# A change to a kernel

A Trainium2 kernel in Tile for eight cores. Each change is traced through the code before it is run; then its result is given, and at the end why.

## The inputs

From the reference program:

~~~python
D_MODEL = 1024
BATCH = 1
SEQ = 256
DEPTH = 2
GRID_W = 64
CTX_LEN = 256
N_MIXERS = 2
N_HYENA = (DEPTH + N_MIXERS - 1) // N_MIXERS
N_MLSTM = DEPTH // N_MIXERS
N_SUB = 3
N_MOD = 3 * N_SUB
D_FF = 2816
NORM_EPS = 1e-6
POS_BASE = 10000.0
HY_ORDER = 2
HY_SHORT = 3
HY_EMB = 33
HY_BANDS = (HY_EMB - 1) // 2
HY_FILT_HIDDEN = 64
HY_DECAY_SLOW = -math.log(1e-2) / 1.5
HY_DECAY_FAST = -math.log(1e-2) / 0.3
ML_INNER = 2 * D_MODEL
ML_HEADS = 4
ML_HEAD_DIM = ML_INNER // ML_HEADS
ML_QKV_BLOCK = 4
ML_CONV = 3
ML_CHUNK = 64
ML_NORM_EPS = 1e-5
ML_FGATE_BIAS_LO = 3.0
ML_FGATE_BIAS_HI = 6.0
kernel_name = 'hyena_mlstm_macaron_dit'
~~~

The reference program's inputs, by name, type and shape, before any split over the cores:

~~~text
x: bfloat16 [1, 256, 1024]
c: bfloat16 [1, 1024]
ctx: bfloat16 [1, 256, 1024]
c_ctx: bfloat16 [1024]
ada_w: bfloat16 [2, 1024, 9216]
ada_b: bfloat16 [2, 9216]
norm_g: bfloat16 [2, 3, 1024]
final_g: bfloat16 [1024]
ffn_w_in: bfloat16 [2, 2, 1024, 5632]
ffn_w_out: bfloat16 [2, 2, 2816, 1024]
hy_w_in: bfloat16 [1, 1024, 3072]
hy_b_in: bfloat16 [1, 3072]
hy_conv_w: bfloat16 [1, 3, 3072]
hy_conv_b: bfloat16 [1, 3072]
hy_f_w1: bfloat16 [1, 33, 64]
hy_f_b1: bfloat16 [1, 64]
hy_f_w2: bfloat16 [1, 64, 64]
hy_f_b2: bfloat16 [1, 64]
hy_f_w3: bfloat16 [1, 64, 4096]
hy_f_b3: bfloat16 [1, 4096]
hy_f_freq: bfloat16 [1, 2, 64]
hy_log_decay: bfloat16 [1, 2, 2, 1024]
hy_skip: bfloat16 [1, 2, 1024]
hy_w_out: bfloat16 [1, 1024, 1024]
hy_b_out: bfloat16 [1, 1024]
ml_w_up: bfloat16 [1, 1024, 4096]
ml_conv_w: bfloat16 [1, 3, 2048]
ml_conv_b: bfloat16 [1, 2048]
ml_w_q: bfloat16 [1, 512, 4, 4]
ml_w_k: bfloat16 [1, 512, 4, 4]
ml_w_v: bfloat16 [1, 512, 4, 4]
ml_w_gate: bfloat16 [1, 6144, 16]
ml_b_gate: bfloat16 [1, 16]
ml_norm_g: bfloat16 [1, 2048]
ml_skip: bfloat16 [1, 2048]
ml_w_down: bfloat16 [1, 2048, 1024]
~~~

## The kernel

This version passes the check below. Parts that the changes do not touch are left out, as marked.

~~~python
import math
import numpy as np
import ml_dtypes
from concourse import mybir
import concourse.bass as bass
ACT = mybir.ActivationFunctionType
ALU = mybir.AluOpType
AX = mybir.AxisListType
ET = mybir.EngineType
BF = mybir.dt.bfloat16
F32 = mybir.dt.float32
A8 = ("core_a", "core_b", "hbm")
A4 = ("core_a", "core_b")
RG = [list(range(8))]
def input_shard_spec():
    return {
# ... lines 17 to 29 left out
        "ml_conv_b": (None, A4),
        "ml_norm_g": (None, A4),
        "ml_skip": (None, A4),
# ... lines 33 to 39 stand in the diff
    d, n = 1024, 256
    quarter = d // 4
    omega = 1.0 / (10000.0 ** (np.arange(quarter, dtype=np.float64) / quarter))
# ... lines 43 to 47 left out
    emb = np.concatenate([np.broadcast_to(re[:, None], (rows, 64, d // 2)),
                          np.broadcast_to(ce[None], (rows, 64, d // 2))], -1).reshape(n, d)
    t["pos"] = np.concatenate([emb.T, np.tile(np.eye(128), (8, 1))], 1).astype(np.float32)
    tt = np.arange(n, dtype=np.float64)
# ... lines 52 to 57 stand in the diff
    th = 2 * math.pi * np.outer(tt, f) / 512
    C = np.cos(th)
    S = np.sin(th)
    ny = (-1.0) ** tt
    SI = -S.copy()
    SI[:, 0] = ny
    dft = np.concatenate([C, SI], 1)
# ... lines 65 to 77 left out
    for half in range(2):
# ... lines 79 to 83 left out
    sel = np.zeros((32, 2, 34), np.float32)
# ... lines 85 to 90 left out
    s2 = np.zeros((2, 258), np.float32)
    s2[0, 0:128] = 1
    s2[1, 128:256] = 1
# ... lines 94 to 100 stand in the diff
    nc = tc.nc
    V, SC, PE, GP, SP = nc.vector, nc.scalar, nc.tensor, nc.gpsimd, nc.sync
    T = {k: nc.inline_tensor(v, name="tbl_" + k) for k, v in _tables().items()}
    pid = nc.partition_id(engines=[ET.SP, ET.DVE])
    head = pid // 2
    half = pid % 2
    SYNC = mybir.DependencyInfo(mybir.DependencyClass.Sync, mybir.DependencyReason.DATA)
    MS = {ET.PE, ET.SP, ET.Activation, ET.DVE}
    with tc.manual_schedule(engines=MS), tc.sbuf_pool(name="const", bufs=1) as cp, tc.sbuf_pool(name="work", bufs=2) as wk, \
# ... lines 110 to 117 stand in the diff
            return pt.tile(shape, dt, name=name, tag="tr")
        clk = {"t": 0.0, "last": None, "bytes": 0.0}
        def mm(out, lhsT, rhs, start, stop, n):
# ... lines 121 to 127 stand in the diff
            for _ in range(min(n, len(pending))):
                if pending[0][2] and pending[0][2] not in passed:
                    return
                key, fn, _ = pending.pop(0)
                clk["bytes"] += max(SIZE.get(key, 0.27), 0.1)
                d = fn()
                if inst is not None:
                    tc.add_manual_dep(d.ins, inst.ins.name, SYNC, reason="pace")
# ... lines 136 to 139 left out
        def load(key, out, in_, after=None):
            pending.append((key, lambda: dma(out, in_, SIZE.get(key, 0.27), 1.1), after))
        recent = []
        def dma(out, in_, size=0.0, limit=None):
            d = SP.dma_start(out=out, in_=in_)
            if limit:
                tot = size
                for q, n in reversed(recent):
                    tot += n
                    if tot > limit:
                        tc.add_manual_dep(d.ins, q.ins.name, SYNC, reason="depth")
                        break
            recent.append((d, size))
            return d
        cs = ct([128, 2], BF, "cs")
        ada = [ct([128, 9216], BF, "ada")] * 2
        idb = ct([128, 128], BF, "idb")
        vp = ct([67, 128], BF, "vp")
        xs = ct([128, 2, 2, 128], BF, "xs")
        posid = ct([128, 384], F32, "posid")
        posr = posid[:, 0:256]
        idf = posid[:, 256:384]
        wi = [ct([128, 2, 8, 352], BF, "wi%d" % i) for i in range(2)] * 2
        wo = [ct([128, 3, 1024], BF, "wo%d" % i) for i in range(2)] * 2
# ... lines 164 to 166 left out
        fv = ct([64, 4], BF, "fv")
        feats = ct([33, 256], F32, "feats")
# ... lines 169 to 181 stand in the diff
        msk = ct([128, 2, 256], BF, "msk")
        sel = ct([32, 2, 34], F32, "sel")
        s2 = ct([2, 258], F32, "s2")
        bgi = ct([2, 1], BF, "bgi")
        bgf = ct([34, 1], BF, "bgf")
# ... lines 187 to 199 stand in the diff
        dma(fv[:, 2:4], ins["hy_f_freq"][0].rearrange("o k -> k o"))
        dma(xs[:, 1], ins["ctx"][0].rearrange("(i p) f -> p i f", p=128))
        dma(fw2b[:], ins["hy_f_w2"][0])
# ... lines 203 to 217 left out
        for g in range(2):
            for h in range(2):
                load("wi0", *q_wi(0, g, h))
            if g == 0:
                load("fl", w3[0:64], ins["hy_f_w3"][0].rearrange("k (j n) -> k j n", n=1024)[:, :, sl])
                load("fl", w3[64:65], ins["hy_f_b3"].rearrange("o (j n) -> o j n", n=1024)[:, :, sl])
        q_wo(0)
# ... lines 225 to 231 stand in the diff
        load("vp", vp[28:31, :], ins["hy_b_in"].rearrange("o (j n) -> (o j) n", n=1024)[:, sl])
        load("vp", vp[31:34, :], ins["hy_conv_b"].rearrange("o (j n) -> (o j) n", n=1024)[:, sl])
        load("vp", vp[34:43, :], ins["hy_conv_w"].rearrange("o w (j n) -> (o w j) n", n=1024)[:, sl])
        load("vp", vp[43:55, :], ins["ml_conv_w"].rearrange("o w (t n) -> (o w t) n", n=128))
        load("vp", vp[55:59, :], ins["ml_conv_b"].rearrange("o (t n) -> (o t) n", n=128))
        load("vp", vp[59:63, :], ins["ml_norm_g"].rearrange("o (t n) -> (o t) n", n=128))
        load("vp", vp[63:67, :], ins["ml_skip"].rearrange("o (t n) -> (o t) n", n=128))
# ... lines 239 to 245 stand in the diff
        q_ffn(1)
        for j in range(9):
            load("ada1", ada[1][:, 1024 * j:1024 + 1024 * j], ins["ada_w"][1][:, 1024 * j:1024 + 1024 * j], "m0")
        q_ffn(2)
        load("mlc", bdm[:], T["bdm"][:].rearrange("p (a b) -> p a b", b=4))
        for i, nm in enumerate(("ml_w_q", "ml_w_k", "ml_w_v")):
# ... lines 252 to 258 left out
        load("mlc", bgi[:], bg[:, 0, bass.ds(head, 1)])
        load("mlc", bgf[32:34, :], bg[:, 1, bass.ds(head, 1)])
        usrc = ins["ml_w_up"][0].rearrange("(k p) n -> p k n", p=128)
# ... lines 262 to 268 stand in the diff
        mhalf = ct([128, 2], F32, "mhalf")
        V.memset(mhalf[:], -0.5)
        def xchg(stream, parts):
            outs_ = [p[0] for p in parts]
            with tc.collective(replica_groups=RG, shared_outs=outs_, sems=len(parts), stream=stream) as cc:
                incs = []
                for s, (o, i, kw) in zip(cc.sems, parts):
                    incs.append(cc.remote_dma_broadcast_einops(o, i, remote_sem=s, **kw))
                for s, inc, (o, i, kw) in zip(cc.sems, incs, parts):
                    cc.wait_inc(s, inc, acquire=[o])
        def copy_any(i, out, in_):
            if i % 2:
                return SC.copy(out=out, in_=in_)
            return V.tensor_copy(out=out, in_=in_)
# ... lines 283 to 289 stand in the diff
            return vt2[:, r:r + n]
        def ada_send(l, c0, n, key):
            need(key)
            p = mm_ps("adap")
            pv = p[:, 0:n * 16].rearrange("p (n s c) -> p n s c", s=8, c=2)
# ... lines 295 to 317 left out
        CI = {"L": 0, "C": 1}
        hs = {}
        G = {}
# ... lines 321 to 369 stand in the diff
            def gv(f, g):
# ... lines 371 to 377 stand in the diff
                M = 128 if f < 2 else 96
                pp = [pre[f], gv(f, 1)] if first else [gv(f, 0), gv(f, 1)]
# ... lines 380 to 413 stand in the diff
            fvf = ct([64, 4], F32, "fvf")
            V.tensor_copy(out=fvf[:], in_=fv[:])
# ... lines 416 to 424 left out
            for layer in range(2):
# ... lines 426 to 436 left out
                if layer == 0:
                    h1 = ct([64, 256], F32, "h1f")
                    SC.activation(h1[:], w[:], ACT.Sin)
                    cur, wgt = h1, w2f
                else:
# ... lines 442 to 449 stand in the diff
                V.tensor_tensor(out=hk[:, t].rearrange("p a n -> p (a n)"), in0=p[:], in1=hc["wins"][t][:], op=ALU.mult)
            for o in range(2):
# ... lines 452 to 454 left out
            ks = ct([128, 2, 2, 2, 128], BF, "ks")
# ... lines 456 to 493 left out
            dgh = ct([128, 3, 3, 128], BF, "dgh")
# ... lines 495 to 497 left out
            cbn = ct([128, 2], F32, "cbn")
            V.tensor_tensor(out=cbn[:], in0=vcol(31, 2), in1=nrm[:], op=ALU.mult)
# ... lines 500 to 509 stand in the diff
            rs = rstd(nm, sr)
            xp = wt([128, 3, 258], BF, "hxp" + nm)
            GP.memset(xp[:, :, 0:1], 0.0)
            GP.memset(xp[:, :, 257:258], 0.0)
            bt = wt([128, 3], F32, "hbt" + nm)
# ... lines 515 to 547 left out
            for o in range(2):
# ... lines 549 to 576 left out
                py = mm_ps("py")
# ... lines 578 to 581 left out
                zn = wt([128, 256], BF, "zn" + nm)
                V.tensor_tensor(out=zn[:], in0=a[:], in1=xo[:, o], op=ALU.mult)
                z = zn[:]
            zg = wt([128, 8, 256], BF, "rv" + nm)
            xchg(nm, [(zg[:], z, dict(repeat="R p f -> S p R f"))])
            ensure("m0c")
# ... lines 588 to 593 stand in the diff
                mm(po[:, 0:256], hwo[:, k, :], zg[:, k, :], k == 0, k == 7, 256)
            h2 = wt([128, 256], F32, "h" + nm)
# ... lines 596 to 601 stand in the diff
            for i in range(3):
                for t in range(4):
                    V.tensor_tensor(bd[:, i, t], wqr[:, i, t].unsqueeze(1).to_broadcast([128, 32, 4]), bdm[:], op=ALU.mult)
            dgm = ct([128, 4, 3, 128], BF, "dgm")
# ... lines 606 to 608 left out
            xm = ct([128, 4, 2, 258], BF, "xm", "hwi")
# ... lines 610 to 626 left out
            for hf in range(2):
                V.tensor_scalar(out=gw[:, :, :, hf, :], in0=gp[:, 0:128].rearrange("p (a di h) -> p a h di", a=8, h=4), scalar1=0.5, scalar2=None, op0=ALU.mult)
            bgif = ct([2, 1], F32, "bgif")
# ... lines 630 to 645 stand in the diff
            def up(t):
                p = ps_[t] = mm_ps("xm")
                for k in range(8):
                    mm(p[:, 0:257], wup[:, 0, k, 128 * t:128 * t + 128], ev[:, k, 0:257], k == 0, k == 7, 257)
            def evac(t):
                p = ps_[t]
                bt = wt([128, 1], F32, "mbt" + nm)
                V.tensor_copy(out=bt[:], in_=p[:, 256:257])
                t1 = wt([128, 256], BF, "t1" + nm)
                V.tensor_tensor(out=t1[:], in0=p[:, 0:256], in1=rb[:], op=ALU.mult)
                SC.activation(xm[:, t, b, 1:257], t1[:], ACT.Identity, bias=bt[:])
            def conv(t):
                q = mm_ps("mcv")
                for w in range(3):
                    mm(q[:, 0:256], dgm[:, t, w, :], xm[:, t, b, w:w + 256], w == 0, w == 2, 256)
                SC.activation(xc[:, t, 256 * b:256 * b + 256], q[:, 0:256], ACT.Silu, bias=vcol(55 + t))
            up(0)
            up(1)
            rb = ml["rb" + nm] = bcast(nm, rs)
            evac(0)
            evac(1)
            yield 0
            up(2)
            evac(2)
            conv(0)
            yield 0
            up(3)
            evac(3)
# ... lines 674 to 681 stand in the diff
                yield from gen
            ensure("m0a" if nm == "L" else "hC")
            pq = payload(nm, G["gs00"], G["m0a"][:, 0, c:c + 1])
            yield 0.9
            yield from ffn(nm, 0, *pq, lambda: (ensure("m0b"), G["g00"][:, c:c + 1])[1])
            pq = payload(nm, G["gs01"], G["m0b"][:, 1, c:c + 1])
# ... lines 688 to 690 left out
            pq = payload(nm, G["gs02"], G["m0c"][:, 1, c:c + 1])
# ... lines 692 to 700 left out
        done = set()
        def background():
# ... lines 703 to 766 left out
            yield ("at", 65.0)
            yield from ml_prep()
# ... lines 769 to 777 stand in the diff
                del gens[n], ready[n]
                return
            ready[n] = y[1] if isinstance(y, tuple) else clk["t"] + y
            pump(None, 1000)
        def ensure(ev):
            while ev not in done:
                advance("B")
        advance("B")
# ... lines 786 to 911 stand in the diff
        V.bn_aggr(out=mv[:], in_=st6[:])
        ve = ct([128, 1], F32, "ve")
# ... lines 914 to 967 stand in the diff
~~~

## The check

Each version is built for the chip and then run in the instruction-level simulator with its race detector on. The run must end, and the outputs must be finite and agree with the reference within bounds. A version can fail by a data race, a semaphore race, a deadlock, NaN or inf, wrong values, a read of memory that it has not written, or a refusal by the build. The simulator fills memory that was never written with NaN and refuses most reads of bytes that still belong to an earlier tile. Tile gives a tile its slot at its first write; tiles of one tag take their slots in the order in which the code first writes them, while other ready work may be reordered; a deadlock over slots is found when the kernel is built.

## Change 1, to the kernel above

~~~diff
--- before.py
+++ after.py
@@ -33,7 +33,7 @@
         "ml_w_q": (None, A4, None, None),
         "ml_w_k": (None, A4, None, None),
         "ml_w_v": (None, A4, None, None),
-        "ml_w_down": (None, None, A8),
+        "ml_w_down": (None, A4, None),
     }
 def _tables():
     t = {}
@@ -52,6 +52,7 @@
     tn = tt / (n - 1)
     bands = np.linspace(1e-4, 15, 16)
     ang = (2 * math.pi / n) * tt[:, None] * bands[None]
+    t["idb"] = np.eye(128)
     t["feats"] = np.ascontiguousarray(np.concatenate([tn[:, None], np.cos(ang), -np.sin(ang)], -1).T).astype(np.float32)
     t["ntn"] = np.ascontiguousarray(-tn.reshape(2, 128).T).astype(np.float32)
     f = np.arange(256, dtype=np.float64)
@@ -94,7 +95,7 @@
     s2[0, 256] = 1
     s2[1, 257] = 1
     t["s2"] = s2
-    for k in ("dft", "kdft", "idft", "bdm", "msk"):
+    for k in ("dft", "kdft", "idft", "bdm", "idb", "msk"):
         t[k] = np.ascontiguousarray(t[k]).astype(ml_dtypes.bfloat16)
     return t
 def kernel(tc, ins, outs):
@@ -110,8 +111,14 @@
             tc.psum_pool(name="ps", bufs=6) as ps, tc.psum_pool(name="pt", bufs=2) as pt:
         def ct(shape, dt, name, tag=None):
             return cp.tile(shape, dt, name=name, tag=tag or name)
+        ONE = ("ev", "rv", "sb", "zg", "hi", "hx", "fa", "fr", "fw", "ks", "wi", "ss", "sr", "pa", "pb", "pc", "pd",
+               "za", "zn", "zt", "hb", "yf", "sq", "SD", "gs", "gr", "gf", "gi", "gl", "hf", "fo")
         def wt(shape, dt, name, bufs=None, tag=None):
-            return wk.tile(shape, dt, name=name, tag=tag or name, bufs=bufs or (1 if (tag or name)[:2] in ("ev", "rv", "sb", "zg", "hi", "hx", "fa", "fr", "fw", "ks", "wi", "ss", "sr", "pa", "pb", "pc", "pd", "za", "zn", "zt", "hb", "yf", "sq") else 2))
+            if tag is None:
+                tag = name
+                if name[-1] in "PQ" and name[:-1] != "h":
+                    tag = name[:-1] + {"P": "L", "Q": "C"}[name[-1]]
+            return wk.tile(shape, dt, name=name, tag=tag, bufs=bufs or (1 if tag[:2] in ONE else 2))
         def mm_ps(name="mm"):
             return ps.tile([128, 512], F32, name=name, tag="mm")
         def tr_ps(shape, dt, name="tr"):
@@ -121,7 +128,7 @@
             clk["last"] = PE.matmul(out, lhsT, rhs, start=start, stop=stop)
             clk["t"] += max(n, 60) / 2100.0 + 0.003
         SIZE = {"wi0": 0.36, "wi1": 0.36, "wi2": 0.36, "wi3": 0.36, "fl": 0.05, "vp": 0.03, "mlc": 0.05,
-                "hwi": 0.5, "hwo": 0.5, "wdn": 1.0, "wup": 0.52}
+                "hwi": 0.5, "hwo": 0.5, "wdn": 0.27, "wup": 0.52}
         pending = []
         passed = set()
         def pump(inst, n=1):
@@ -169,13 +176,14 @@
         ntn = ct([128, 2], F32, "ntn")
         w3 = ct([65, 4, 128], BF, "w3")
         dcy = ct([128, 4, 128], BF, "dcy")
-        dft = ct([128, 2, 512], BF, "dft")
+        hyA = ct([128, 4096], BF, "hyA")
+        dft = hyA[:, 0:1024].rearrange("p (a b) -> p a b", a=2)
         kdft = ct([128, 2, 384], BF, "kdft")
-        idft = ct([128, 4, 256], BF, "idft")
+        idft = hyA[:, 1024:2048].rearrange("p (a b) -> p a b", a=4)
         hwi = ct([128, 3, 8, 128], BF, "hwi")
         hwo = ct([128, 8, 128], BF, "hwo")
         wup = ada[0][:, 0:8192].rearrange("p (a k n) -> p a k n", a=2, k=8)
-        wdn = ct([128, 16, 128], BF, "wdn")
+        wdn = hyA[:].rearrange("p (a b) -> p a b", a=4)
         bdm = ct([128, 32, 4], BF, "bdm")
         wqr = ct([128, 3, 4, 4], BF, "wqr")
         wgl = ct([128, 3, 4, 16], BF, "wgl")
@@ -187,13 +195,14 @@
         sl = bass.ds(pid * 128, 128)
         dma(cs[:, 0:1], ins["c"].rearrange("o k -> k o"))
         dma(cs[:, 1:2], ins["c_ctx"][:].unsqueeze(1))
+        dma(idb[:], T["idb"][:])
+        dma(xs[:, 0], ins["x"][0].rearrange("(i p) f -> p i f", p=128))
         dma(ada[0][:, 0:2048], ins["ada_w"][0][:, 0:2048])
+        dma(vp[18:24, :], ins["norm_g"].rearrange("l s n -> (l s) n"))
+        dma(vp[0:18, :], ins["ada_b"].rearrange("l (j n) -> (l j) n", n=1024)[:, sl])
+        dma(posid[:], T["pos"][sl, :])
         dma(dcy[:], ins["hy_log_decay"][0].rearrange("a b n -> (a b) n").unsqueeze(0).to_broadcast([128, 4, 128]))
         dma(ntn[:], T["ntn"][:])
-        dma(xs[:, 0], ins["x"][0].rearrange("(i p) f -> p i f", p=128))
-        dma(posid[:], T["pos"][sl, :])
-        dma(vp[18:24, :], ins["norm_g"].rearrange("l s n -> (l s) n"))
-        dma(vp[0:18, :], ins["ada_b"].rearrange("l (j n) -> (l j) n", n=1024)[:, sl])
         dma(fw1b[:], ins["hy_f_w1"][0])
         dma(feats[:], T["feats"][:])
         dma(fv[:, 0:1], ins["hy_f_b1"].rearrange("o k -> k o"))
@@ -225,7 +234,7 @@
         for j in range(2, 5):
             load("ada0a", ada[0][:, 1024 * j:1024 + 1024 * j], ins["ada_w"][0][:, 1024 * j:1024 + 1024 * j])
         load("kdft", kdft[:], T["kdft"][:].rearrange("p (a b) -> p a b", a=2))
-        load("dft", dft[:], T["dft"][:].rearrange("p (a b) -> p a b", a=2))
+        load("dft", dft, T["dft"][:].rearrange("p (a b) -> p a b", a=2))
         load("vp", vp[24:25, :], ins["final_g"][:].unsqueeze(0))
         load("vp", vp[25:26, :], ins["hy_b_out"][:, :])
         load("vp", vp[26:28, :], ins["hy_skip"][0])
@@ -239,7 +248,7 @@
         hsrc = ins["hy_w_in"][0].rearrange("(k p) n -> p k n", p=128)
         for j in range(3):
             load("hwi", hwi[:, j], hsrc[:, :, bass.ds(pid * 128 + 1024 * j, 128)])
-        load("idft", idft[:], T["idft"][:].rearrange("p (a b) -> p a b", a=4))
+        load("idft", idft, T["idft"][:].rearrange("p (a b) -> p a b", a=4))
         for j in range(5, 9):
             load("ada0b", ada[0][:, 1024 * j:1024 + 1024 * j], ins["ada_w"][0][:, 1024 * j:1024 + 1024 * j])
         load("hwo", hwo[:], ins["hy_w_out"][0].rearrange("(k p) n -> p k n", p=128))
@@ -262,7 +271,8 @@
         for j in range(2):
             for h in range(2):
                 load("wup", wup[:, j, 4 * h:4 * h + 4], usrc[:, 4 * h:4 * h + 4, bass.ds(head * 512 + 2048 * j, 512)], "m1")
-        load("wdn", wdn[:], ins["ml_w_down"][0].rearrange("(k p) n -> p k n", p=128))
+        for j in range(4):
+            load("wdn", wdn[:, j], ins["ml_w_down"][0][128 * j:128 * j + 128], "hyC")
         q_ffn(3)
         onesb = ct([128, 1], BF, "onesb")
         V.memset(onesb[:], 1.0)
@@ -283,7 +293,6 @@
         silc = ct([128, 2], BF, "silc")
         SC.activation(silc[:], onesb[:].to_broadcast([128, 2]), ACT.Silu)
         SC.activation(silc[:], cs[:], ACT.Silu)
-        V.tensor_copy(out=idb[:], in_=idf)
         vt = ct([128, 67], F32, "vt")
         vt2 = ct([128, 67], F32, "vt2")
         def vcol(r, n=1):
@@ -321,49 +330,55 @@
         def payload(nm, gs, shift):
             h = hs[nm]
             c = CI[nm]
-            pl = wt([128, 258], BF, "pl" + nm)
-            V.tensor_scalar(out=pl[:, 0:256], in0=h[:], scalar1=gs[:, c:c + 1], scalar2=None, op0=ALU.mult)
-            V.tensor_copy(out=pl[:, 256:258], in_=shift.to_broadcast([128, 2]))
-            sq = wt([128, 256], BF, "sq" + nm)
+            n = h.shape[1]
+            pl = wt([128, n + 2], BF, "pl" + nm)
+            V.tensor_scalar(out=pl[:, 0:n], in0=h[:], scalar1=gs[:, c:c + 1], scalar2=None, op0=ALU.mult)
+            V.tensor_copy(out=pl[:, n:n + 2], in_=shift.to_broadcast([128, 2]))
+            ev = wt([128, 8, n + 2], BF, "ev" + nm)
+            xchg(nm, [(ev[:], pl[:], dict(repeat="R p f -> S p R f"))])
+            sq = wt([128, n], BF, "sq" + nm)
             SC.activation(sq[:], h[:], ACT.Square)
-            return pl, sq
-        def send(nm, pl, sq):
+            return ev, sq
+        def send(nm, sq):
+            nt = sq.shape[1] // 128
             sp = tr_ps([128, 2], F32, "ssp")
-            for i in range(2):
+            for i in range(nt):
                 mm(sp[:, i:i + 1], sq[:, 128 * i:128 * i + 128], onesb[:], True, True, 1)
-            ss = wt([128, 2], F32, "ss" + nm)
-            V.tensor_copy(out=ss[:], in_=sp[:])
-            ev = wt([128, 8, 258], BF, "ev" + nm)
-            sr = wt([128, 8, 2], F32, "sr" + nm)
-            xchg(nm, [(ev[:], pl[:], dict(repeat="R p f -> S p R f")),
-                      (sr[:], ss[:], dict(repeat="R p i -> S p R i"))])
-            return ev, sr
+            ss = wt([128, nt], F32, "ss" + nm)
+            V.tensor_copy(out=ss[:], in_=sp[:, 0:nt])
+            sr = wt([128, 8, nt], F32, "sr" + nm)
+            xchg(nm + "s", [(sr[:], ss[:], dict(repeat="R p i -> S p R i"))])
+            return sr
         def rstd(nm, sr):
-            xx = wt([128, 2], F32, "xx" + nm)
+            nt = sr.shape[2]
+            xx = wt([128, nt], F32, "xx" + nm)
             V.tensor_reduce(out=xx[:], in_=sr[:].rearrange("p r i -> p i r"), axis=AX.X, op=ALU.add)
             V.tensor_scalar(out=xx[:], in0=xx[:], scalar1=1.0 / 1024, scalar2=1e-6, op0=ALU.mult, op1=ALU.add)
-            rs = wt([128, 2], F32, "rs" + nm)
-            GP.tensor_tensor(rs[:], xx[:], mhalf[:], op=ALU.pow)
+            rs = wt([128, nt], F32, "rs" + nm)
+            GP.tensor_tensor(rs[:], xx[:], mhalf[:, 0:nt], op=ALU.pow)
             return rs
         def bcast(nm, rs):
+            nt = rs.shape[1]
             bp = tr_ps([128, 256], F32, "bp")
-            for i in range(2):
+            for i in range(nt):
                 mm(bp[:, 128 * i:128 * i + 128], rs[:, i:i + 1].to_broadcast([128, 128]), idf, True, True, 512)
-            rb = wt([128, 256], F32, "rb" + nm)
-            SC.copy(out=rb[:], in_=bp[:])
+            rb = wt([128, 128 * nt], F32, "rb" + nm)
+            SC.copy(out=rb[:], in_=bp[:, 0:128 * nt])
             return rb
         def reduce_update(nm, rv, gate):
+            n = rv.shape[2]
             sp = mm_ps("sum")
             for r in range(8):
-                mm(sp[:, 0:256], idb[:], rv[:, r, :], r == 0, r == 7, 256)
-            h2 = wt([128, 256], F32, "h" + nm)
-            V.scalar_tensor_tensor(out=h2[:], in0=sp[:, 0:256], scalar=gate, in1=hs[nm][:], op0=ALU.mult, op1=ALU.add)
+                mm(sp[:, 0:n], idb[:], rv[:, r, :], r == 0, r == 7, n)
+            h2 = wt([128, n], F32, "h" + nm)
+            V.scalar_tensor_tensor(out=h2[:], in0=sp[:, 0:n], scalar=gate, in1=hs[nm][:], op0=ALU.mult, op1=ALU.add)
             hs[nm] = h2
-        def ffn(nm, i, pl, sq, gate):
-            ev, sr = send(nm, pl, sq)
-            yield 3.0
+        def ffn(nm, i, ev, sq, gate):
+            n = ev.shape[2] - 2
+            sr = send(nm, sq)
+            yield 2.3 if n == 256 else 1.6
             need("wi%d" % i)
-            hid = wt([128, 3, 256], BF, "hid" + nm)
+            hid = wt([128, 3, n], BF, "hid" + nm)
             rs = rstd(nm, sr)
             rb = None
             first = i == 0 and nm == "L"
@@ -371,7 +386,7 @@
                 M = 128 if f < 2 else 96
                 p = mm_ps("gv")
                 for k in range(8):
-                    mm(p[0:M, 0:257], wi[i][:, g, k, 128 * f:128 * f + M], ev[:, k, 0:257], k == 0, k == 7, 257)
+                    mm(p[0:M, 0:n + 1], wi[i][:, g, k, 128 * f:128 * f + M], ev[:, k, 0:n + 1], k == 0, k == 7, n + 1)
                 return p
             pre = [gv(f, 0) for f in range(3)] if first else None
             for f in range(3):
@@ -380,34 +395,37 @@
                 if f == 0:
                     rb = bcast(nm, rs)
                 bb = wt([128, 2], F32, "bb" + nm)
-                t1 = wt([128, 256], BF, "t1" + nm)
-                t2 = wt([128, 256], BF, "t2" + nm)
-                sg = wt([128, 256], BF, "sg" + nm)
-                V.tensor_copy(out=bb[0:M, 0:1], in_=pp[0][0:M, 256:257])
-                V.tensor_tensor(out=t1[0:M], in0=pp[0][0:M, 0:256], in1=rb[0:M], op=ALU.mult)
+                t1 = wt([128, n], BF, "t1" + nm)
+                t2 = wt([128, n], BF, "t2" + nm)
+                sg = wt([128, n], BF, "sg" + nm)
+                V.tensor_copy(out=bb[0:M, 0:1], in_=pp[0][0:M, n:n + 1])
+                V.tensor_tensor(out=t1[0:M], in0=pp[0][0:M, 0:n], in1=rb[0:M], op=ALU.mult)
                 SC.activation(sg[0:M], t1[0:M], ACT.Silu, bias=bb[0:M, 0:1])
-                V.tensor_copy(out=bb[0:M, 1:2], in_=pp[1][0:M, 256:257])
-                V.tensor_tensor(out=t2[0:M], in0=pp[1][0:M, 0:256], in1=rb[0:M], op=ALU.mult)
+                V.tensor_copy(out=bb[0:M, 1:2], in_=pp[1][0:M, n:n + 1])
+                V.tensor_tensor(out=t2[0:M], in0=pp[1][0:M, 0:n], in1=rb[0:M], op=ALU.mult)
                 V.scalar_tensor_tensor(out=hid[0:M, f, :], in0=t2[0:M], scalar=bb[0:M, 1:2], in1=sg[0:M], op0=ALU.add, op1=ALU.mult)
                 yield 0
             need("wo%d" % i)
-            sb = wt([128, 8, 256], BF, "sb" + nm)
-            ob = [mm_ps("wo") for _ in range(4)]
+            sb = wt([128, 8, n], BF, "sb" + nm)
+            per = 512 // n
+            nb = 8 // per
+            ob = [mm_ps("wo") for _ in range(nb)]
             def wmm(m, f):
                 M = 128 if f < 2 else 96
-                mm(ob[m // 2][:, 256 * (m % 2):256 * (m % 2) + 256], wo[i][0:M, f, 128 * m:128 * m + 128], hid[0:M, f, :], f == 0, f == 2, 256)
-            for b in range(4):
+                mm(ob[m // per][:, n * (m % per):n * (m % per) + n], wo[i][0:M, f, 128 * m:128 * m + 128], hid[0:M, f, :], f == 0, f == 2, n)
+            for b in range(nb):
                 for f in range(2):
-                    wmm(2 * b, f)
-            for b in range(4):
-                wmm(2 * b, 2)
-                for f in range(3):
-                    wmm(2 * b + 1, f)
-                copy_any(b, sb[:, 2 * b:2 * b + 2, :], ob[b][:].rearrange("p (a b) -> p a b", a=2))
+                    wmm(per * b, f)
+            for b in range(nb):
+                wmm(per * b, 2)
+                for j in range(1, per):
+                    for f in range(3):
+                        wmm(per * b + j, f)
+                copy_any(b, sb[:, per * b:per * b + per, :], ob[b][:].rearrange("p (a b) -> p a b", a=per))
             passed.add("%s%d" % (nm, i))
-            rv = wt([128, 8, 256], BF, "rv" + nm)
+            rv = wt([128, 8, n], BF, "rv" + nm)
             xchg(nm, [(rv[:], sb[:], dict(rearrange="R p S f -> S p R f"))])
-            yield 3.2
+            yield 3.0 if n == 256 else 2.2
             reduce_update(nm, rv, gate())
         hc = {}
         def filters():
@@ -442,8 +460,8 @@
                     SC.activation(h2a[0:64, :], w[:], ACT.Sin)
                 yield 2.5
             need("kdft")
-            hk = ct([128, 2, 4, 128], BF, "hk")
-            hsq = ct([128, 2, 4, 128], BF, "hsq")
+            hk = hyA[:, 2048:3072].rearrange("p (a b c) -> p a b c", a=2, b=4)
+            hsq = hyA[:, 3072:4096].rearrange("p (a b c) -> p a b c", a=2, b=4)
             for t in range(2):
                 p = mm_ps("flt3")
                 mm(p[:], h2a[:, 128 * t:128 * t + 128], w3[:].rearrange("k j n -> k (j n)"), True, True, 512)
@@ -500,10 +518,10 @@
             skp = ct([128, 2], F32, "skp")
             V.tensor_tensor(out=skp[:], in0=vcol(26, 2), in1=inv[:], op=ALU.mult)
             hc.update(dgh=dgh, cbn=cbn, skp=skp)
-        def hyena(nm, pl, sq):
+        def hyena(nm, ev, sq):
             c = CI[nm]
-            ev, sr = send(nm, pl, sq)
-            yield 3.0
+            sr = send(nm, sq)
+            yield 2.3
             ensure("hy")
             need("hwi")
             kf, nrm, dgh, cbn, skp = (hc[k] for k in ("kf", "nrm", "dgh", "cbn", "skp"))
@@ -588,6 +606,7 @@
             hb = wt([128, 256], F32, "hb" + nm)
             SC.activation(hb[:], hs[nm][:], ACT.Identity, bias=G["gb1"][:, c:c + 1])
             yield 2.9
+            passed.add("hy" + nm)
             need("hwo")
             po = mm_ps("hout")
             for k in range(8):
@@ -596,6 +615,11 @@
             V.scalar_tensor_tensor(out=h2[:], in0=po[:, 0:256], scalar=G["g01"][:, c:c + 1], in1=hb[:], op0=ALU.mult, op1=ALU.add)
             hs[nm] = h2
         ml = {}
+        xc = ct([128, 4, 512], BF, "xc")
+        kk = ct([128, 4, 512], BF, "kk")
+        vv = ct([128, 4, 512], BF, "vv")
+        qq = ct([128, 4, 128], BF, "qq")
+        MM = ct([2, 2, 512], F32, "MM")
         def ml_prep():
             need("mlc")
             bd = ct([128, 3, 4, 32, 4], BF, "bd")
@@ -630,16 +654,21 @@
             V.tensor_copy(out=bgif[:], in_=bgi[:])
             bgff = ct([34, 1], F32, "bgff")
             V.tensor_copy(out=bgff[32:34, :], in_=bgf[32:34, :])
-            xc = ct([128, 4, 512], BF, "xc")
-            ml.update(bdf=bdf, gw=gw, dgm=dgm, xm=xm, xc=xc, bgif=bgif, bgff=bgff)
-        def ml_stream(nm, pl, sq):
+            fc = ct([2, 512], F32, "fc", "e1")
+            gg = ct([2, 512], F32, "gg", "hwo")
+            one2 = ct([2, 256], F32, "one2", "h1f")
+            V.memset(one2[:], 1.0)
+            ml.update(fc=fc, gg=gg, one2=one2)
+            ml.update(bdf=bdf, gw=gw, dgm=dgm, xm=xm, bgif=bgif, bgff=bgff)
+        def ml_stream(nm, ev, sq):
             c = CI[nm]
             b = 1 - c
-            ev, sr = send(nm, pl, sq)
-            yield 3.0
+            sr = send(nm, sq)
+            yield 2.3
             ensure("ml")
             need("wup")
-            xm, xc, dgm = ml["xm"], ml["xc"], ml["dgm"]
+            xm, dgm, bdf = ml["xm"], ml["dgm"], ml["bdf"]
+            gwf = ml["gw"][:].rearrange("p a h f d -> p a (h f d)")
             rs = rstd(nm, sr)
             ml["ev" + nm] = ev
             ps_ = {}
@@ -674,8 +703,84 @@
             conv(1)
             yield 0
             conv(2)
-            yield 0.5
+            yield 0.7
             conv(3)
+            if nm == "L":
+                uo = ct([128, 8, 129], BF, "uo", "dgh")
+                V.tensor_copy(out=uo[:, :, 0:128], in_=ev[:, :, bass.ds(half * 128, 128)])
+                V.tensor_copy(out=uo[:, :, 128:129], in_=ev[:, :, 256:257])
+                ro = ct([128, 128], F32, "ro")
+                V.tensor_copy(out=ro[:], in_=rb[:, bass.ds(half * 128, 128)])
+            yield 0.7
+            gps = mm_ps("gates")
+            for t in range(4):
+                mm(gps[0:32, 0:256], gwf[:, t], xc[:, t, 256 * b:256 * b + 256], t == 0, False, 256)
+                mm(gps[0:32, 0:256], gwf[:, 4 + t], xm[:, t, b, 1:257], False, t == 3, 256)
+            gsn = wt([32, 256], F32, "gsn" + nm, tag="yf" + nm)
+            V.tensor_copy(out=gsn[:], in_=gps[0:32, 0:256])
+            grv = wt([32, 256], F32, "grv" + nm, tag="hb" + nm)
+            xchg("A", [(grv[:], gsn[:], dict(rearrange="R (S g) f -> S (R g) f"))])
+            if nm == "L":
+                xco = ct([128, 4, 128], BF, "xco")
+                V.tensor_copy(out=xco[:], in_=xc[:, :, bass.ds(half * 128 + 256, 128)])
+                sx = ct([128, 4, 128], BF, "sx")
+                sz = ct([128, 4, 128], BF, "sz")
+                for t in range(4):
+                    p = mm_ps("pzz")
+                    for k in range(8):
+                        mm(p[:, 0:129], wup[:, 1, k, 128 * t:128 * t + 128], uo[:, k, :], k == 0, k == 7, 129)
+                    bt = wt([128, 1], F32, "zbt")
+                    V.tensor_copy(out=bt[:], in_=p[:, 128:129])
+                    t1 = wt([128, 128], BF, "zt1")
+                    V.tensor_tensor(out=t1[:], in0=p[:, 0:128], in1=ro[:], op=ALU.mult)
+                    SC.activation(sz[:, t], t1[:], ACT.Silu, bias=bt[:])
+                pq = mm_ps("pq")
+                for t in range(4):
+                    mm(pq[:, 128 * t:128 * t + 128], bdf[:, 0, t], xco[:, t], True, True, 128)
+                SC.copy(out=qq[:].rearrange("p t n -> p (t n)"), in_=pq[:])
+            else:
+                yield 2.0
+            for t in range(4):
+                p = mm_ps("pk")
+                mm(p[:, 0:256], bdf[:, 1, t], xc[:, t, 256 * b:256 * b + 256], True, True, 256)
+                SC.copy(out=kk[:, t, 256 * b:256 * b + 256], in_=p[:, 0:256])
+            if nm == "C":
+                yield 0
+            while nm == "L" and "gC" not in done:
+                yield 0.5
+            gates(b, grv)
+            done.add("g" + nm)
+            for st in range(2):
+                p = mm_ps("pv")
+                for t in range(4):
+                    mm(p[:, 128 * t:128 * t + 128], xm[:, t, b, 1 + 128 * st:129 + 128 * st], bdf[:, 2, t], True, True, 128)
+                SC.copy(out=vv[:, 2 * b + st], in_=p[:])
+            if nm == "L":
+                for t in range(4):
+                    V.tensor_scalar(out=sx[:, t], in0=xco[:, t], scalar1=vcol(63 + t), scalar2=None, op0=ALU.mult)
+                V.tensor_tensor(out=sx[:], in0=sx[:], in1=sz[:], op=ALU.mult)
+                for t in range(4):
+                    V.tensor_scalar(out=sz[:, t], in0=sz[:, t], scalar1=vcol(59 + t), scalar2=None, op0=ALU.mult)
+                ml.update(sx=sx, sz=sz)
+        def gates(b, grv):
+            n0 = 256 * b
+            fc, gg, one2 = ml["fc"], ml["gg"], ml["one2"]
+            gt = mm_ps("gt")
+            mm(gt[0:34, 0:256], sel[:, 0], grv[:], True, False, 1024)
+            mm(gt[0:34, 0:256], sel[:, 1], grv[:, ::-1], False, True, 1024)
+            fa = wt([2, 256], F32, "gfa", tag="fa")
+            SC.activation(fa[:], gt[32:34, 0:256], ACT.Abs, bias=ml["bgff"][32:34, :])
+            SC.activation(fa[:], fa[:], ACT.Exp, scale=-1.0)
+            SC.activation(fa[:], fa[:], ACT.Ln, bias=1.0)
+            fr = wt([2, 256], F32, "gfr", tag="fr")
+            V.tensor_scalar(out=fr[:], in0=gt[32:34, 0:256], scalar1=ml["bgff"][32:34, :], scalar2=0.0, op0=ALU.add, op1=ALU.min)
+            gi = wt([2, 256], F32, "gi", tag="fr2")
+            V.tensor_scalar(out=gi[:], in0=gt[0:2, 0:256], scalar1=ml["bgif"][:], scalar2=None, op0=ALU.add)
+            lf = wt([2, 256], F32, "glf", tag="fw")
+            V.tensor_tensor(out=lf[:], in0=fr[:], in1=fa[:], op=ALU.subtract)
+            V.tensor_tensor_scan(fc[:, n0:n0 + 256], one2[:, 0:256], lf[:], fc[:, 255:256] if b else 0.0, op0=ALU.mult, op1=ALU.add)
+            V.tensor_tensor(out=gg[:, n0:n0 + 256], in0=gi[:], in1=fc[:, n0:n0 + 256], op=ALU.subtract)
+            V.tensor_tensor_scan(MM[:, 0, n0:n0 + 256], gg[:, n0:n0 + 256], gg[:, n0:n0 + 256], MM[:, 0, 255:256] if b else 0.0, op0=ALU.max, op1=ALU.max)
         def stream(nm):
             c = CI[nm]
             def run(gen):
@@ -769,9 +874,10 @@
             done.add("ml")
         gens = {"L": stream("L"), "C": stream("C"), "B": background()}
         ready = {"L": 5.9, "C": 10.0, "B": 0.0}
-        ORDER = "LCB"
+        steps = {"L": 0, "C": 0, "B": 0}
         def advance(n):
             clk["t"] = max(clk["t"], ready[n])
+            steps[n] += 1
             try:
                 y = next(gens[n])
             except StopIteration:
@@ -786,126 +892,63 @@
         clk["t"] = 5.9
         ready["B"] = 6.5
         while "L" in gens or "C" in gens:
-            cand = [n for n in ORDER if n in gens]
-            n = min(cand, key=lambda n: (max(ready[n], clk["t"]), ORDER.index(n)))
-            if n == "B" and len(cand) > 1:
-                pass
+            cand = list(gens)
+            n = min(cand, key=lambda n: (max(ready[n], clk["t"] + 0.3), n == "B", steps[n]))
             advance(n)
-        xm, xc, bdf, gw, bgif, bgff = (ml[k] for k in ("xm", "xc", "bdf", "gw", "bgif", "bgff"))
-        evL, rbL = ml["evL"], ml["rbL"]
-        kk = ct([128, 4, 512], BF, "kk")
-        vv = ct([128, 4, 512], BF, "vv")
         m1, gs12, g12 = G["m1"], G["gs12"], G["g12"]
-        gps = mm_ps("gates")
-        gwf = gw[:].rearrange("p a h f d -> p a (h f d)")
-        for t in range(4):
-            PE.matmul(gps[0:32, :], gwf[:, t], xc[:, t, :], start=(t == 0), stop=False)
-            PE.matmul(gps[0:32, :].rearrange("p (b n) -> p b n", b=2), gwf[:, 4 + t], xm[:, t, :, 1:257], start=False, stop=(t == 3))
-        gsn = ct([32, 512], F32, "gsn", "dft")
-        V.tensor_copy(out=gsn[:], in_=gps[0:32, :])
-        grv = ct([32, 512], F32, "grv", "idft")
-        xchg("A", [(grv[:], gsn[:], dict(rearrange="R (S g) f -> S (R g) f"))])
-        uo = ct([128, 8, 129], BF, "uo", "dgh")
-        V.tensor_copy(out=uo[:, :, 0:128], in_=evL[:, :, bass.ds(half * 128, 128)])
-        V.tensor_copy(out=uo[:, :, 128:129], in_=evL[:, :, 256:257])
-        ro = ct([128, 128], F32, "ro")
-        V.tensor_copy(out=ro[:], in_=rbL[:, bass.ds(half * 128, 128)])
-        xco = ct([128, 4, 128], BF, "xco")
-        V.tensor_copy(out=xco[:], in_=xc[:, :, bass.ds(half * 128 + 256, 128)])
-        qq = ct([128, 4, 128], BF, "qq")
-        pq = mm_ps("pq")
-        for t in range(4):
-            PE.matmul(pq[:, 128 * t:128 * t + 128], bdf[:, 0, t], xco[:, t], start=True, stop=True)
-        V.tensor_copy(out=qq[:].rearrange("p t n -> p (t n)"), in_=pq[:])
-        for t in range(4):
-            p = mm_ps("pk")
-            PE.matmul(p[:], bdf[:, 1, t], xc[:, t], start=True, stop=True)
-            copy_any(t + 1, kk[:, t], p[:])
-        S = mm_ps("S")
-        for t in range(4):
-            PE.matmul(S[:], qq[:, t], kk[:, t], start=(t == 0), stop=(t == 3))
-        for st in range(4):
-            p = mm_ps("pv")
-            for t in range(4):
-                PE.matmul(p[:, 128 * t:128 * t + 128], xm[:, t, st // 2, 1 + 128 * (st % 2):129 + 128 * (st % 2)], bdf[:, 2, t], start=True, stop=True)
-            copy_any(st, vv[:, st], p[:])
-        sz = ct([128, 4, 128], BF, "sz")
-        for t in range(4):
-            p = mm_ps("pzz")
-            for k in range(8):
-                PE.matmul(p[:, 0:129], wup[:, 1, k, 128 * t:128 * t + 128], uo[:, k, :], start=(k == 0), stop=(k == 7))
-            bt = wt([128, 1], F32, "zbt")
-            V.tensor_copy(out=bt[:], in_=p[:, 128:129])
-            t1 = wt([128, 128], BF, "zt1")
-            V.tensor_tensor(out=t1[:], in0=p[:, 0:128], in1=ro[:], op=ALU.mult)
-            SC.activation(sz[:, t], t1[:], ACT.Silu, bias=bt[:])
-        sx = ct([128, 4, 128], BF, "sx")
-        for t in range(4):
-            V.tensor_scalar(out=sx[:, t], in0=xco[:, t], scalar1=vcol(63 + t), scalar2=None, op0=ALU.mult)
-        gt = mm_ps("gt")
-        PE.matmul(gt[0:34, :], sel[:, 0], grv[:], start=True, stop=False)
-        PE.matmul(gt[0:34, :].rearrange("p (b n) -> p b n", b=2), sel[:, 1], grv[:].rearrange("p (b n) -> p b n", b=2)[:, :, ::-1], start=False, stop=True)
-        fr = wt([2, 512], F32, "fr_", tag="sbC")
-        V.tensor_scalar(out=fr[:], in0=gt[32:34, :], scalar1=bgff[32:34, :], scalar2=None, op0=ALU.add)
-        fa = wt([2, 512], F32, "fa_", tag="evC")
-        SC.activation(fa[:], fr[:], ACT.Abs)
-        SC.activation(fa[:], fa[:], ACT.Exp, scale=-1.0)
-        SC.activation(fa[:], fa[:], ACT.Ln, bias=1.0)
-        lf = ct([2, 512], F32, "lf", "hsq")
-        V.scalar_tensor_tensor(out=lf[:], in0=fr[:], scalar=0.0, in1=fa[:], op0=ALU.min, op1=ALU.subtract)
-        fc = ct([2, 512], F32, "fc", "hwo")
-        one2 = ct([2, 512], F32, "one2", "hk")
-        V.memset(one2[:], 1.0)
-        V.tensor_tensor_scan(fc[:], one2[:], lf[:], 0.0, op0=ALU.mult, op1=ALU.add)
-        gg = ct([2, 512], F32, "gg", "e1")
-        V.scalar_tensor_tensor(out=gg[:], in0=gt[0:2, :], scalar=bgif[:], in1=fc[:], op0=ALU.add, op1=ALU.subtract)
-        MM = wt([2, 2, 512], F32, "MM", tag="rvC")
-        V.tensor_tensor_scan(MM[:, 0], gg[:], gg[:], 0.0, op0=ALU.max, op1=ALU.max)
-        V.tensor_tensor(out=MM[:, 1], in0=MM[:, 0], in1=fc[:], op=ALU.add)
+        fc, gg = ml["fc"], ml["gg"]
+        V.tensor_tensor(out=MM[:, 1, 256:512], in0=MM[:, 0, 256:512], in1=fc[:, 256:512], op=ALU.add)
         mA = ct([2, 2, 128], F32, "mA")
         mB = ct([2, 2, 128], F32, "mB")
         V.tensor_copy(out=mA[:], in_=MM[:, :, bass.ds(half * 128 + 256, 128)])
         V.tensor_copy(out=mB[:], in_=MM[:, :, bass.ds(384 - half * 128, 128)][:, :, ::-1])
-        mj = tr_ps([128, 4], F32, "mj")
-        for a in range(2):
-            PE.matmul(mj[:, 2 * a:2 * a + 1], mA[:, a], s2[:, 256:257], start=True, stop=True)
-            PE.matmul(mj[:, 2 * a + 1:2 * a + 2], mB[:, a], s2[:, 257:258], start=True, stop=True)
-        nM = ct([128, 2], F32, "nM")
-        V.tensor_scalar(out=nM[:], in0=mj[:, 0:2], scalar1=-1.0, scalar2=None, op0=ALU.mult)
-        em = ct([128, 2], F32, "em")
-        SC.activation(em[:], mj[:, 2:4], ACT.Exp, scale=-1.0)
-        qn = ct([128, 2], F32, "qn")
-        sd = []
+        S = mm_ps("S")
+        for t in range(4):
+            mm(S[:], qq[:, t], kk[:, t], t == 0, t == 3, 512)
+        Dg = []
         for d in range(2):
             p = mm_ps("Dg")
             if d == 0:
-                PE.matmul(p[:], s2[:, 0:128], gg[:], start=True, stop=False)
+                mm(p[:], s2[:, 0:128], gg[:], True, False, 2048)
             else:
-                PE.matmul(p[:].rearrange("p (b n) -> p b n", b=2), s2[:, 128:256], gg[:].rearrange("p (b n) -> p b n", b=2)[:, :, ::-1], start=True, stop=False)
-            PE.matmul(p[:, 256:512], idb[:], msk[:, d], start=False, stop=True)
+                mm(p[:].rearrange("p (b n) -> p b n", b=2), s2[:, 128:256], gg[:].rearrange("p (b n) -> p b n", b=2)[:, :, ::-1], True, False, 2048)
+            mm(p[:, 256:512], idb[:], msk[:, d], False, True, 256)
+            Dg.append(p)
+        mj = tr_ps([128, 4], F32, "mj")
+        for a in range(2):
+            mm(mj[:, 2 * a:2 * a + 1], mA[:, a], s2[:, 256:257], True, True, 60)
+            mm(mj[:, 2 * a + 1:2 * a + 2], mB[:, a], s2[:, 257:258], True, True, 60)
+        nM = ct([128, 2], F32, "nM")
+        V.tensor_scalar(out=nM[:], in0=mj[:, 0:2], scalar1=-1.0, scalar2=None, op0=ALU.mult)
+        qn = ct([128, 2], F32, "qn")
+        em = ct([128, 2], F32, "em")
+        sd = []
+        for d in range(2):
             D = wt([128, 512], F32, "Dm", tag="win%d" % d)
-            SC.activation(D[:], p[:], ACT.Exp, bias=nM[:, d:d + 1])
-            o = wt([128, 512], F32, "SD", tag=("sbL", "rvL")[d])
+            SC.activation(D[:], Dg[d][:], ACT.Exp, bias=nM[:, d:d + 1])
+            if d == 0:
+                SC.activation(em[:], mj[:, 2:4], ACT.Exp, scale=-1.0)
+            o = wt([128, 512], BF, "SD%d" % d)
             V.scalar_tensor_tensor(out=o[:], in0=S[:], scalar=512.0 ** -0.5, in1=D[:], op0=ALU.mult, op1=ALU.mult, accum_out=qn[:, d:d + 1])
             sd.append(o)
-        aq = ct([128, 2], F32, "aq")
-        SC.activation(aq[:], qn[:], ACT.Abs)
         den = ct([128, 2], F32, "den")
-        V.tensor_tensor(out=den[:], in0=aq[:], in1=em[:], op=ALU.max)
+        V.scalar_tensor_tensor(out=den[:], in0=qn[:], scalar=-1.0, in1=qn[:], op0=ALU.mult, op1=ALU.max)
+        V.tensor_tensor(out=den[:], in0=den[:], in1=em[:], op=ALU.max)
         rf = ct([128, 2], F32, "rf")
         V.reciprocal(out=rf[:], in_=den[:])
-        pm1 = ct([128, 512], F32, "pm1", "kf0")
-        V.tensor_scalar(out=pm1[:], in0=sd[0][:], scalar1=rf[:, 0:1], scalar2=None, op0=ALU.mult)
-        pm = ct([128, 512], BF, "pm")
-        V.scalar_tensor_tensor(out=pm[:], in0=sd[1][:], scalar=rf[:, 1:2], in1=pm1[:], op0=ALU.mult, op1=ALU.add)
-        tp = tr_ps([128, 4, 128], BF, "pmt")
+        dg = ct([128, 2, 128], BF, "dg")
+        for d in range(2):
+            V.tensor_scalar(out=dg[:, d], in0=idb[:], scalar1=rf[:, d:d + 1], scalar2=None, op0=ALU.mult)
+        tp = mm_ps("pmt")
         for st in range(4):
-            PE.transpose(tp[:, st], pm[:, 128 * st:128 * st + 128], idb[:])
+            for d in range(2):
+                mm(tp[:, 128 * st:128 * st + 128], sd[d][:, 128 * st:128 * st + 128], dg[:, d], d == 0, d == 1, 128)
         pT = ct([128, 4, 128], BF, "pT")
-        V.tensor_copy(out=pT[:], in_=tp[:])
+        V.tensor_copy(out=pT[:, 0:2], in_=tp[:, 0:256].rearrange("p (a b) -> p a b", a=2))
+        SC.copy(out=pT[:, 2:4], in_=tp[:, 256:512].rearrange("p (a b) -> p a b", a=2))
         ph = mm_ps("ph")
         for st in range(4):
-            PE.matmul(ph[:], pT[:, st], vv[:, st], start=(st == 0), stop=(st == 3))
+            mm(ph[:], pT[:, st], vv[:, st], st == 0, st == 3, 512)
         st6 = ct([128, 6], F32, "st6")
         V.bn_stats(out=st6[:], in_=ph[:])
         mv = ct([128, 2], F32, "mv")
@@ -914,54 +957,64 @@
         V.tensor_scalar(out=ve[:], in0=mv[:, 1:2], scalar1=1e-5, scalar2=None, op0=ALU.add)
         rv_ = ct([128, 1], F32, "rv_")
         GP.tensor_tensor(rv_[:], ve[:], mhalf[:, 0:1], op=ALU.pow)
+        nmr = ct([128, 1], F32, "nmr")
+        V.scalar_tensor_tensor(out=nmr[:], in0=mv[:, 0:1], scalar=-1.0, in1=rv_[:], op0=ALU.mult, op1=ALU.mult)
         hn = ct([128, 512], BF, "hn")
-        V.tensor_scalar(out=hn[:], in0=ph[:], scalar1=mv[:, 0:1], scalar2=rv_[:], op0=ALU.subtract, op1=ALU.mult)
-        tp2 = tr_ps([128, 4, 128], BF, "hnt")
-        for t in range(4):
-            PE.transpose(tp2[:, t], hn[:, 128 * t:128 * t + 128], idb[:])
+        V.tensor_scalar(out=hn[:, 0:256], in0=ph[:, 0:256], scalar1=mv[:, 0:1], scalar2=rv_[:], op0=ALU.subtract, op1=ALU.mult)
+        SC.activation(hn[:, 256:512], ph[:, 256:512], ACT.Identity, bias=nmr[:], scale=rv_[:])
         ya = ct([128, 4, 128], BF, "ya")
-        for t in range(4):
-            V.scalar_tensor_tensor(out=ya[:, t], in0=tp2[:, t], scalar=vcol(59 + t), in1=sx[:, t], op0=ALU.mult, op1=ALU.add)
         yb = ct([128, 4, 128], BF, "yb")
-        V.tensor_tensor(out=yb[:], in0=ya[:], in1=sz[:], op=ALU.mult)
-        yg = wi[0][:].rearrange("p a k n -> p (a k n)")[:, 0:4096].rearrange("p (r t f) -> p r t f", r=8, t=4)
-        xchg("L", [(yg, yb[:], dict(repeat="R p t f -> S p R t f"))])
+        for h2 in range(2):
+            tp2 = tr_ps([128, 2, 128], BF, "hnt")
+            for t in range(2):
+                PE.transpose(tp2[:, t], hn[:, 256 * h2 + 128 * t:256 * h2 + 128 * t + 128], idb[:])
+            V.tensor_tensor(out=ya[:, 2 * h2:2 * h2 + 2], in0=tp2[:], in1=ml["sz"][:, 2 * h2:2 * h2 + 2], op=ALU.mult)
+            V.tensor_tensor(out=yb[:, 2 * h2:2 * h2 + 2], in0=ya[:, 2 * h2:2 * h2 + 2], in1=ml["sx"][:, 2 * h2:2 * h2 + 2], op=ALU.add)
         need("wdn")
-        pdn = mm_ps("pdn")
-        for h_ in range(4):
-            for t in range(4):
-                PE.matmul(pdn[:, 0:256].rearrange("p (a b) -> p a b", a=2), wdn[:, 4 * h_ + t, :], yg[:, 2 * h_:2 * h_ + 2, t, :], start=(h_ == 0 and t == 0), stop=(h_ == 3 and t == 3))
-        h2 = wt([128, 256], F32, "hL")
-        V.scalar_tensor_tensor(out=h2[:], in0=pdn[:, 0:256], scalar=m1[:, 5, 0:1], in1=hs["L"][:], op0=ALU.mult, op1=ALU.add)
-        hs["L"] = h2
-        pq = payload("L", gs12, m1[:, 6, 0:1])
-        for _ in ffn("L", 3, *pq, lambda: g12[:, 0:1]):
-            pass
-        h = hs["L"]
-        hf = ct([128, 256], BF, "hf")
-        V.tensor_scalar(out=hf[:], in0=h[:], scalar1=vcol(24), scalar2=None, op0=ALU.mult)
-        sq = ct([128, 256], BF, "sqf")
-        SC.activation(sq[:], h[:], ACT.Square)
-        sp = tr_ps([128, 2], F32, "spf")
-        for i in range(2):
-            PE.matmul(sp[:, i:i + 1], sq[:, 128 * i:128 * i + 128], onesb[:], start=True, stop=True)
-        ssf = ct([128, 2], F32, "ssf")
-        V.tensor_copy(out=ssf[:], in_=sp[:])
-        tp3 = tr_ps([128, 2, 128], BF, "fot")
-        for i in range(2):
-            PE.transpose(tp3[:, i], hf[:, 128 * i:128 * i + 128], idb[:])
-        fo = ct([128, 2, 128], BF, "fo")
-        SC.copy(out=fo[:], in_=tp3[:])
-        fg = wt([128, 8, 2, 128], BF, "fg", tag="evC")
-        sg2 = ct([128, 8, 2], F32, "sg2")
-        xchg("L", [(fg[:], fo[:], dict(repeat="R p i f -> S p R i f")),
-                   (sg2[:], ssf[:], dict(repeat="R p i -> S p R i"))])
-        xr = ct([128, 2], F32, "xr")
-        V.tensor_reduce(out=xr[:], in_=sg2[:].rearrange("p r i -> p i r"), axis=AX.X, op=ALU.add)
-        V.tensor_scalar(out=xr[:], in0=xr[:], scalar1=1.0 / 1024, scalar2=1e-6, op0=ALU.mult, op1=ALU.add)
-        rr = ct([128, 2], F32, "rr")
-        GP.tensor_tensor(rr[:], xr[:], mhalf[:], op=ALU.pow)
-        for i in range(2):
-            oo = wt([128, 8, 128], BF, "oo", tag=("sbL", "rvL")[i])
-            V.tensor_scalar(out=oo[:], in0=fg[:, :, i, :], scalar1=rr[:, i:i + 1], scalar2=None, op0=ALU.mult)
-            (SP if i == 0 else SC).dma_start(out=outs[0][0, 128 * i:128 * i + 128, :], in_=oo[:].rearrange("p r f -> p (r f)"))
+        ysb = wt([128, 8, 128], BF, "sbL")
+        for g in range(2):
+            p = mm_ps("pdn")
+            for m in range(4):
+                for t in range(4):
+                    mm(p[:, 128 * m:128 * m + 128], wdn[:, t, 512 * g + 128 * m:512 * g + 128 * m + 128], yb[:, t], t == 0, t == 3, 128)
+            copy_any(g, ysb[:, 4 * g:4 * g + 4], p[:].rearrange("p (a b) -> p a b", a=4))
+        yrv = wt([128, 8, 128], BF, "rvL")
+        xchg("A", [(yrv[:], ysb[:], dict(rearrange="R p S f -> S p R f"))])
+        CI.update({"P": 0, "Q": 0})
+        def last_half(nm, i):
+            po = mm_ps("pdo")
+            for hd in range(4):
+                mm(po[:, 0:128], idb[:], yrv[:, 2 * hd + i], hd == 0, hd == 3, 128)
+            h = wt([128, 128], F32, "h" + nm)
+            V.scalar_tensor_tensor(out=h[:], in0=po[:, 0:128], scalar=m1[:, 5, 0:1], in1=hs["L"][:, 128 * i:128 * i + 128], op0=ALU.mult, op1=ALU.add)
+            hs[nm] = h
+            pq = payload(nm, gs12, m1[:, 6, 0:1])
+            yield 0.8
+            yield from ffn(nm, 3, *pq, lambda: g12[:, 0:1])
+            h = hs[nm]
+            hf = wt([128, 128], BF, "hf" + nm)
+            V.tensor_scalar(out=hf[:], in0=h[:], scalar1=vcol(24), scalar2=None, op0=ALU.mult)
+            sq = wt([128, 128], BF, "sq" + nm)
+            SC.activation(sq[:], h[:], ACT.Square)
+            yield 0.4
+            tp3 = tr_ps([128, 128], BF, "fot")
+            PE.transpose(tp3[:], hf[:], idb[:])
+            fo = wt([128, 128], BF, "fo" + nm)
+            V.tensor_copy(out=fo[:], in_=tp3[:])
+            fg = wt([128, 8, 128], BF, "rv" + nm)
+            xchg(nm, [(fg[:], fo[:], dict(repeat="R p f -> S p R f"))])
+            sr = send(nm, sq)
+            yield 2.5
+            rr = rstd(nm, sr)
+            oo = wt([128, 8, 128], BF, "sb" + nm)
+            V.tensor_scalar(out=oo[:, 0:4], in0=fg[:, 0:4], scalar1=rr[:], scalar2=None, op0=ALU.mult)
+            SC.activation(oo[:, 4:8], fg[:, 4:8], ACT.Copy, scale=rr[:])
+            for g in range(2):
+                SP.dma_start(out=outs[0][0, 128 * i:128 * i + 128, 512 * g:512 * g + 512], in_=oo[:, 4 * g:4 * g + 4].rearrange("p r f -> p (r f)"))
+        gens.clear()
+        gens.update({"P": last_half("P", 0), "Q": last_half("Q", 1)})
+        ready = {"P": clk["t"], "Q": clk["t"]}
+        steps = {"P": 0, "Q": 0}
+        while gens:
+            n = min(gens, key=lambda n: (max(ready[n], clk["t"] + 0.3), steps[n]))
+            advance(n)
~~~

### Trace

1. The diff, hunk by hunk.
- `ml_w_down` becomes row-sharded over A4. A bf16 table `idb` is added and loaded by DMA.
- `wt` gets `ONE`, and names ending in P/Q map to the L/C tags.
- `hyA` [128,4096] BF now holds `dft`, `idft`, `hk`, `hsq`, and later `wdn`. The `wdn` load is gated on `"hyC"`.
- `payload` sends `ev` at once; `send` only carries the statistic on stream `nm + "s"`. `ffn` is generic in n (256 or 128).
- Gates, q, k, v and z move into `ml_stream`. `xc`, `kk`, `vv`, `qq`, `MM` are allocated early. `fc`, `gg`, `one2` go on tags e1, hwo, h1f.
- The scheduler key changes. The tail splits tokens into streams P and Q, and the down projection becomes partial sums plus an exchange on "A".

2. `idb`. `t["idb"] = np.eye(128)` stands before the cast loop that now names it, so the DMA moves bf16 to bf16. `idf` remains the F32 view of `posid`, still used as rhs in `bcast`. Every reader of `idb` has one writer.

3. `hyA` ranges in elements: dft 0–1024, idft 1024–2048, hk 2048–3072, hsq 3072–4096. They are disjoint, and wdn covers 0–4096. Can the `wdn` DMA overwrite `idft` or `dft` before a hyena read? `passed.add("hyC")` comes after C's exchange of `z`, so C's transform reads are already issued. L starts at 5.9 against 10.0 for C and runs the same phases, so its hyena reads should be earlier in the code. The entry also sits behind the `wup` loads gated on `"m1"` in a FIFO. Tile orders the write after those reads because all views belong to one tile. The old reuses of tags dft, idft, hk and hsq (`gsn`, `grv`, `one2`, `lf`) are removed in the same diff. Some transform lines are left out; nothing printed reads the Hyena tables in `hyA` later.

4. Down projection values. A4 indexes the pair, as `head = pid // 2` does, so each core holds 512 rows of its head. The four loads fill `wdn[:, j]` with rows 128j to 128j+127. For g=0, m=0, t=0..3, lhsT is `wdn[:, t, 0:128]` and rhs `yb[:, t]`; the last trip, g=1, m=3, takes columns 896–1023. Result block S goes to core S, and `yrv[:, R]` holds core R's part. `last_half` sums `2 * hd + i` over four heads, which is the set of cores with half = i. The token half and the `hs["L"]` slice agree.

5. Slot reuse in the tail. `yrv` is on rvL, and so is P's `rv`. Does Q read `yrv` before P's `rv` is first written? P's first step ends at `yield 0.8`; Q's key is then clk + 0.3, so Q goes next and issues its four matmuls. P's `rv` comes two yields or more later. `ysb` on sbL is read by the exchange before P's `sb`. `hP` is exempt from the mapping and keeps two slots, so `hs[nm]` is readable while `h2` is written.

6. Tags e1, hwo, h1f, dgh. `gg` (hwo) is first written in C's `gates`, after both hyenas' `hwo` matmuls provided that L is not behind C by more than a whole block. `uo` (dgh) is written by L after `conv(3)`; C's hyena must be issued by then. Two FFNs, each with two exchange waits, separate the two points, while C lags by about 4 units. `h1` has only filter readers. The e1 owner is left out. No slot cycle shows.

7. The gate scan. C has b=0 and n0=0; L has b=1 and n0=256. L needs `fc[:, 255:256]` and `MM[:, 0, 255:256]` from C; `while nm == "L" and "gC" not in done` holds it until C has issued `gates`. L adds 0.5 each wait, so C is selected in time and the loop ends. The scan's initial value becomes a [2,1] SBUF operand; the Trainium skill mentions `tensor_tensor_scan` with a pointer scalar. `MM[:, 1, 256:512]` alone is filled, and `mA` and `mB` read starts 256 or 384 with 128 columns, all written. The log-sigmoid as min(x,0) − ln(1+exp(−|x|)) is preserved.

8. Mixing order. `vv[:, 2 * b + st]` equals the old index `st` with `xm[:, t, st // 2]`. `kk` halves are 0–255 and 256–511. `sx` is multiplied by the unscaled `sz` before `sz` takes the norm gain, so `tp2*sz + sx` equals the old formula. The dynamic `xc` read starts at 256 or 384, the L half that `conv` has just written.

9. The attention tail. `sd[d].T @ dg[:, d]`, accumulated over d, transposes and scales; each 128-column group opens after the previous one closes, so one start flag does not cut another open sum. `den` is max(−qn, qn, em). V reads columns 0–255 and SC 256–511 of the banks `tp` and `ph`. Is that a bank collision? The Trainium skill's PSUM page says two reading engines on one bank × quadrant collide even at disjoint columns. Tile's bank tracker serialises such pairs within one tensor, and both halves belong to one tile.

10. PSUM slots. `S` and two `Dg` hold three of six mm slots, `mj` one tr slot; `tp` and `ph` follow. For n=128, `per` = 4, `nb` = 2: group m=0 stays open in bank 0 and m=4 in bank 1; each closes with f=2 before 1–3 or 5–7 begin. This fits one open group per bank.

11. Shapes for n=128: `ev` [128,8,130], matmul width 129, `sr` [128,8,1], `mhalf[:, 0:1]`, `bcast` filling one block and copying 128 columns. All agree.

12. Operand legality. `SC.activation(fa[:], gt[32:34...], bias=bgff[32:34])` has input and bias both at partition 32. `ACT.Copy` with `scale=rr[:]` is a per-partition pointer; the Trainium skill allows pointer scales in general and gives Copy its own operand handling, without more detail. `accum_out` stays F32 although `o` is BF. Dynamic slices by `half` in the diff are all on V, which has `pid`.

13. Space. Five buffers of 12288 bytes become 8192; MM adds 4096, SD0 and SD1 2048, hP and hQ about 2048, while `pm` and final tiles of several hundred bytes each go. The total cannot be formed, but growth is a few KiB.

14. Streams "Ls", "Cs", "P", "Q", "Ps", "Qs" are new; their cost in semaphores is left open. Each collective names its output in `shared_outs` and acquires it.

15. Weighing. No certain fault was found. The riskiest new access is the `wdn` DMA over the Hyena tables, closed by the `"hyC"` gate with L ahead and by tracking on one tile. Remaining doubts are tag ordering under the new schedule, space, and builder rules. The forecast is a pass.

Verdict before the run: it passes the check (chance of passing: 70 in 100).

### Result

The version passed the check.

## Why change 1 passed

A near version deadlocked:

~~~text
concourse.bass_interp.DeadlockException: Deadlock detected!
Tile grv_2338 (needed by I-2339, InstRemoteDMABroadcastHostgenTriggerAnt from kernel.py::283) is waiting for a slot of tag 'grv' (without tag= or offset=, a tile's tag is its name) of pool 'work' (bufs=1); all of that tag's slots are held by grv_2244.
If the tiles on a line above must be live at the same time, raise bufs= for their tag or give some of them another tag.
Core 0, ins I-2341, InstRemoteDMABroadcastHostgenTriggerAnt from kernel.py::286 deadlocked waiting for instruction I-2339, InstRemoteDMABroadcastHostgenTriggerAnt from kernel.py::283 to complete in instruction I-2341
[cut]
~~~

From that version to this one:

~~~diff
--- before.py
+++ after.py
@@ -717,7 +717,7 @@
                 mm(gps[0:32, 0:256], gwf[:, t], xc[:, t, 256 * b:256 * b + 256], t == 0, False, 256)
                 mm(gps[0:32, 0:256], gwf[:, 4 + t], xm[:, t, b, 1:257], False, t == 3, 256)
-            gsn = wt([32, 256], F32, "gsn")
+            gsn = wt([32, 256], F32, "gsn" + nm, tag="yf" + nm)
             V.tensor_copy(out=gsn[:], in_=gps[0:32, 0:256])
-            grv = wt([32, 256], F32, "grv")
+            grv = wt([32, 256], F32, "grv" + nm, tag="hb" + nm)
             xchg("A", [(grv[:], gsn[:], dict(rearrange="R (S g) f -> S (R g) f"))])
             if nm == "L":
~~~

The place where the near version broke was the gate exchange. Both streams write `grv`, and L may not run `gates(b, grv)` until C has: `while nm == "L" and "gC" not in done: yield 0.5`. So, where L's exchange is written first, both received tiles must be live at once.

The near version named both "grv". The prefix "gr" is in `ONE`, so the tag had one slot, and its message says so: grv_2338 waits for a slot of tag 'grv' (bufs=1) held by grv_2244. By elimination grv_2244 is L's: if C's tile held the slot, C's matmuls could run and free it. Its slot is freed only after L's `sel` matmuls, which PE is given after C's; C's matmuls need C's `grv`, which waits for that slot. The message itself does not say which stream owns which tile; the order in the code does.

The passing line, `grv = wt([32, 256], F32, "grv" + nm, tag="hb" + nm)`, gives each stream its own slot. Its earlier user on that tag, hyena's `hb`, has its printed reader, the `h2` update, before its stream's gates. `gsn` likewise gets `tag="yf" + nm`; that tag's earlier user is left out.

The rule, one live tile per slot and a deadlock found at build, comes from the message and the check's text.

The trace in hindsight. The forecast was right. Its reasons did not reach the place where the near version broke. Step 7 found the loop that holds L for C, but did not ask where L's `grv` sits meanwhile. Step 6 checked e1, hwo, h1f and dgh, not hb and yf.

Step 3 (L's hyena ahead of C's) and step 6 (the owner of e1) rested partly on left-out lines. Step 13 formed no total, and step 14 left the semaphore cost open. The pass settles that this build fits in space, accepts the operands and streams, and has no slot cycle; it settles nothing about a chip.

To carry over. When two interleaved streams share code and one waits for the other before reading its tile, check that every tile held across that wait has a slot per stream, including its tag's `bufs`.
